# A change to a kernel

A Trainium2 kernel in Tile. Each change is traced through the code before it is run; then its result is given, and at the end why.

## The reference

~~~python
import numpy as np
def setup_inputs():
    num_nodes, num_edges, dim = 4096, 65536, 128
    src = np.random.randint(0, num_nodes, size=num_edges)
    dst = np.random.randint(0, num_nodes, size=num_edges)
    return {
        "node_features": np.random.randn(num_nodes, dim).astype(np.float32),
        "edge_index_src": src.astype(np.int32),
        "edge_index_dst": dst.astype(np.int32),
    }
def reference(node_features: np.ndarray, edge_index_src: np.ndarray,
              edge_index_dst: np.ndarray) -> np.ndarray:
    num_nodes, dim = node_features.shape
    output = np.zeros((num_nodes, dim), dtype=np.float32)
    for i in range(len(edge_index_src)):
        output[edge_index_dst[i]] += node_features[edge_index_src[i]]
    return output
import numpy as _np_drawn
_drawn = setup_inputs
def setup_inputs():
    _np_drawn.random.seed(219964988)
    return _drawn()
~~~

## The kernel

This version passes the check below.

~~~python
from contextlib import ExitStack
import concourse.bass as bass
import concourse.tile as tile
from concourse import bass_utils, mybir
from concourse._compat import with_exitstack
from concourse.masks import make_identity, make_lower_triangular
P = 128
F32 = mybir.dt.float32
F32R = mybir.dt.float32r
BF16 = mybir.dt.bfloat16
I32 = mybir.dt.int32
U16 = mybir.dt.uint16
OP = mybir.AluOpType
AX = mybir.AxisListType
NB = 32
NCH = 24
NJ = 22
NH = NCH // 2
NQ = NCH // 4
QH = NQ // 2
CODE0 = 0x2000
ROW0 = P + (CODE0 >> 7)
BIG = 4096.0
KG = 8
GROUPS = (4, 4, 8, 8)
STEPS = {0: [(1, 2)], 1: [(1, 2)], 2: [(1, 1)], 3: [(1, 1), (2, 1)], 4: [(2, 2)], 5: [(2, 1)],
         6: [(2, 1)], 7: [(2, 1)], 9: [(2, 1), (3, 1)], 11: [(2, 1)], 12: [(3, 2)], 13: [(3, 1)],
         14: [(3, 1)], 16: [(3, 1)], 18: [(3, 1)], 20: [(3, 1)]}
WIN = ((0, 7, 0, 64), (7, 14, 4, 100), (14, NJ, 20, P))
GE = 2
GB = 6
@with_exitstack
def kernel_body(
    ctx: ExitStack,
    tc: tile.TileContext,
    node_features: bass.AP,
    edge_index_src: bass.AP,
    edge_index_dst: bass.AP,
    out: bass.AP,
):
    nc = tc.nc
    N, D = node_features.shape
    E = edge_index_src.shape[0]
    T = E // P
    src32 = edge_index_src.tensor.reshape([E]).bitcast(I32)
    dst32 = edge_index_dst.tensor.reshape([E]).bitcast(I32)
    cst = ctx.enter_context(tc.tile_pool(name="cst", bufs=1))
    flagp = ctx.enter_context(tc.tile_pool(name="flagp", bufs=1))
    dram = ctx.enter_context(tc.tile_pool(name="dram", bufs=1, space=bass.MemoryType.DRAM))
    fmax = flagp.tile([P, 16], F32, name="fmax")
    flag_i = flagp.tile([1, 1], I32, name="flag_i")
    x3d = dram.tile([ROW0 + N, 2 * P], F32, name="x3d")
    ident = cst.tile([P, P], F32, name="ident")
    make_identity(nc, ident[:])
    with ExitStack() as fast:
        fast.enter_context(tc.manual_schedule())
        _fast(fast, tc, node_features, src32, dst32, out, ident, fmax, flag_i, x3d, T)
    over = nc.values_load(flag_i[0:1, 0:1], min_val=0, max_val=1)
    with tc.If(over > 0):
        _general(tc, node_features, edge_index_src, edge_index_dst, out, ident)
def _fast(ctx, tc, X, src32, dst32, out, ident, fmax, flag_i, x3d, T):
    nc = tc.nc
    V, S, G, PE = nc.vector, nc.scalar, nc.gpsimd, nc.tensor
    COPY = mybir.ActivationFunctionType.Copy
    RELU = mybir.ActivationFunctionType.Relu
    sb1 = ctx.enter_context(tc.tile_pool(name="sb1", bufs=1))
    sb2 = ctx.enter_context(tc.tile_pool(name="sb2", bufs=2))
    xg = ctx.enter_context(tc.tile_pool(name="xg", bufs=GB))
    ps = ctx.enter_context(tc.tile_pool(name="ps", bufs=2, space=bass.MemoryType.PSUM))
    NT = NCH * NJ
    raw = sb1.tile([P, 5 * NT], I32, name="raw", tag="c1")
    rawd = raw[:, :2 * NT].rearrange("p (t w) -> p t w", w=2)
    raws = raw[:, 2 * NT:4 * NT].rearrange("p (t w) -> p t w", w=2)
    code_i = raw[:, 4 * NT:].bitcast(U16)[:, :NT]
    sblk_i = raw[:, 4 * NT:].bitcast(U16)[:, NT:]
    nc.sync.dma_start(out=rawd[:, :T, :], in_=bass.AP(dst32, 0, [[2 * T, P], [2, T], [1, 2]]))
    nc.scalar.dma_start(out=raws[:, :T, :], in_=bass.AP(src32, 0, [[2 * T, P], [2, T], [1, 2]]))
    V.memset(rawd[:, T:, :], 4096)
    V.memset(raws[:, T:, :], 0)
    NX = 4
    BX = NB // NX
    xf = []
    for i in range(NX):
        xf.append(xg.tile([P, BX, P], F32, name="xf", tag="xg"))
        nc.sync.dma_start(out=xf[i][:], in_=X[i * BX * P:(i + 1) * BX * P, :].rearrange(
            "(s p) f -> p s f", p=P))
    identb = sb1.tile([P, P], BF16, name="identb")
    before = sb1.tile([P, P], BF16, name="before")
    ones = sb1.tile([P, P], BF16, name="ones")
    early = sb1.tile([P, P], BF16, name="early")
    minus = sb1.tile([P, 1], F32, name="minus")
    one = sb1.tile([P, 1], F32, name="one")
    iota = sb1.tile([P, P], U16, name="iota")
    iotas = sb1.tile([P, P], U16, name="iotas")
    V.tensor_copy(out=identb[:], in_=ident[:])
    G.memset(ones[:], 1.0)
    G.affine_select(out=before[:], in_=ones[:], pattern=[[1, P]], base=0,
                    channel_multiplier=-1, compare_op=OP.is_gt, fill=0.0)
    G.affine_select(out=early[:], in_=before[:], pattern=[[1, P]], base=0,
                    channel_multiplier=-1, compare_op=OP.not_equal, fill=BIG)
    G.memset(minus[:], -BIG)
    G.memset(one[:], 1.0)
    G.iota(iota[:], pattern=[[1, P]], base=0, channel_multiplier=0)
    G.iota(iotas[:], pattern=[[1, P]], base=CODE0 >> 7, channel_multiplier=0)
    psi = ps.tile([P, 2, P // 2], I32, name="psi", tag="psi", bufs=1)
    V.tensor_copy(out=psi[:, 0], in_=iota[:].bitcast(I32))
    V.tensor_copy(out=psi[:, 1], in_=iotas[:].bitcast(I32))
    piota, piotas = psi[:, 0].bitcast(U16), psi[:, 1].bitcast(U16)
    p1 = [sb1.tile([P, 2, NJ, P], BF16, name=f"p1{i}", tag=f"t2{i}") for i in range(2)]
    for t in p1:
        for j0, j1, m0, m1 in WIN:
            if m0 > 0:
                G.memset(t[:, :, j0:j1, :m0], 0.0)
            if m1 < P:
                G.memset(t[:, :, j0:j1, m1:], 0.0)
    zero = p1[0][:, 0, :1, 64:]
    zrow = p1[0][:].bitcast(F32)[:, :, :4, 32:]
    for r in (slice(0, P), slice(P, ROW0)):
        for i in range(2):
            nc.sync.dma_start(
                out=x3d[r, i * P:(i + 1) * P].rearrange("p (j m) -> p j m", j=4),
                in_=zrow[:r.stop - r.start, i])
    NL = NJ * 4
    d_lo = raw[:, :2 * NT].bitcast(U16).rearrange("p (t w) -> p t w", w=4)[:, :, 0]
    s_lo = raw[:, 2 * NT:4 * NT].bitcast(U16).rearrange("p (t w) -> p t w", w=4)[:, :, 0]
    kd = sb1.tile([P, NQ, NL, 2], U16, name="kd", tag="K0")
    kb = sb1.tile([P, NQ, NL, 2], BF16, name="kb", tag="K1")
    ka = sb1.tile([P, NQ, NL, 2], U16, name="ka", tag="K2")
    kab = ka[:].bitcast(BF16)
    def by_quad(t):
        return t.rearrange("p (j q l) -> p q j l", q=NQ, l=4)
    def dst_keys(q):
        V.tensor_single_scalar(
            out=kd[:, q].rearrange("p (j l) k -> p j l k", l=4),
            in_=by_quad(d_lo)[:, q, :, :, None].to_broadcast([P, NJ, 4, 2]),
            scalar=7, op=OP.logical_shift_right)
    def codes():
        V.tensor_scalar(out=code_i, in0=s_lo, scalar1=127, scalar2=7,
                        op0=OP.bitwise_and, op1=OP.logical_shift_left)
        V.scalar_tensor_tensor(out=code_i, in0=d_lo, scalar=127, in1=code_i,
                               op0=OP.bitwise_and, op1=OP.bitwise_or)
        V.tensor_single_scalar(out=sblk_i, in_=s_lo, scalar=7, op=OP.logical_shift_right)
        for t, v, bias in ((ka, code_i, CODE0), (kb, sblk_i, 1)):
            for k in range(2):
                S.activation(out=t[:, :, :, k].rearrange("p q (j l) -> p q j l", l=4),
                             in_=by_quad(v), func=COPY, bias=float(bias))
    xr = [sb1.tile([P, NB // 2, 2, P], F32R, name=f"xr{h}") for h in range(2)]
    def x_part(i, v):
        blks = slice(i % 2 * BX, (i % 2 + 1) * BX)
        if v == 0:
            S.copy(out=xr[i // 2][:, blks, 0, :], in_=xf[i][:])
        else:
            for h in range(2):
                bs = slice(i % 2 * BX + h * BX // 2, i % 2 * BX + (h + 1) * BX // 2)
                G.tensor_tensor(out=xr[i // 2][:, bs, 1, :], op=OP.subtract,
                                in0=xf[i][:, h * BX // 2:(h + 1) * BX // 2],
                                in1=xr[i // 2][:, bs, 0, :])
            at = ROW0 + i * BX * P
            nc.sync.dma_start(
                out=x3d[at:at + BX * P, :].rearrange("(s p) w -> p s w", p=P),
                in_=xr[i // 2][:, blks, :, :].rearrange("p s v f -> p s (v f)").bitcast(F32))
    oh1, sums, rank1, v1 = {}, {}, {}, {}
    def onehot(dst, keys2, n, m=P, io=None, m0=0):
        io = (piota if io is None else io)[:, None, m0:m0 + m].to_broadcast([P, n, m])
        V.tensor_tensor(
            out=dst.rearrange("p i (m k) -> p i m k", k=2),
            in0=io.rearrange("p i (m k) -> p i m k", k=2),
            in1=keys2[:, :, None, :].to_broadcast([P, n, m // 2, 2]), op=OP.is_equal)
    def oh1q(q):
        return oh1[q // 2][:, q % 2]
    def oh1s(q):
        if q % 2 == 0:
            oh1[q // 2] = sb1.tile([P, 2, NL, NB], BF16, name="oh1", tag=f"o{q // 2}")
        onehot(oh1q(q), kd[:, q], NL, NB)
        pst = ps.tile([P, 512], F32, name="pst", tag="pso")
        for j in range(NJ):
            PE.matmul(out=pst[:, j:j + 1],
                      lhsT=oh1q(q)[:, 4 * j:4 * j + 4, :].rearrange("p l b -> p (l b)"),
                      rhs=ones[:, :1], start=True, stop=True)
        sums[q] = pst
    def scan(q):
        pst = sums[q]
        sums[q] = sb2.tile([P, NJ], BF16, name="sums")
        V.tensor_tensor_scan(out=sums[q][:], data0=ones[:, :NJ], data1=pst[:, :NJ], initial=0.0,
                             op0=OP.mult, op1=OP.add)
    def counts(q):
        cum = sb1.tile([P, NB, NL], BF16, name="cum", tag=f"c{q % 2}")
        for j0 in range(0, NJ, 4):
            n = min(4, NJ - j0)
            psc = ps.tile([P, 512], F32, name="psc", tag="psA")
            PE.matmul(out=psc[:, :n * P], lhsT=early[:],
                      rhs=oh1q(q)[:, 4 * j0:4 * (j0 + n), :].rearrange("p t b -> p (t b)"),
                      start=True, stop=j0 + n == 1)
            for j in range(max(j0, 1), j0 + n):
                PE.matmul(out=psc[:, (j - j0) * P:(j - j0 + 1) * P],
                          lhsT=sums[q][:, j - 1:j].to_broadcast([P, P]), rhs=identb[:],
                          start=False, stop=j == j0 + n - 1)
            S.activation(out=cum[:, :, 4 * j0:4 * (j0 + n)], func=RELU, bias=minus[:],
                         in_=psc[:, :n * P].rearrange("p (t b) -> p b t", b=NB))
            yield
        psr = ps.tile([P, 512], F32, name="psr", tag="pso")
        for b in range(NB):
            PE.matmul(out=psr[:, :NL], lhsT=identb[:], rhs=cum[:, b, :],
                      start=b == 0, stop=b == NB - 1)
        rank1[q] = sb2.tile([P, 4, NJ, 2], BF16, name="rank1", bufs=3)
        for k in range(2):
            S.copy(out=rank1[q][:, :, :, k], in_=psr[:, :NL].rearrange("p (j l) -> p l j", l=4))
    def count(q, n=99):
        for _ in range(n):
            next(counting[q], None)
    counting = [counts(q) for q in range(NQ)]
    def spread1(q):
        v1[q] = sb1.tile([P, NL, 2, NB], BF16, name="v1", tag=f"A{q % 2}")
        for k, key in ((0, kab), (1, kb[:])):
            V.tensor_tensor(
                out=v1[q][:, :, k, :].rearrange("p t (b k) -> p t b k", k=2),
                in0=oh1q(q).rearrange("p t (b k) -> p t b k", k=2),
                in1=key[:, q, :, None, :].to_broadcast([P, NL, NB // 2, 2]), op=OP.mult)
    def place(q):
        at = (q % 2 * QH + q // 2) * 4
        return slice(at, at + 4)
    sa = sb1.tile([P, NCH, NB], BF16, name="sa")
    sbk = sb1.tile([P, NCH, NB], BF16, name="sbk")
    def move1(q, meanwhile):
        psm = ps.tile([P, 512], F32, name="psm", tag="misc", bufs=1)
        for l in range(4):
            t = p1[l // 2]
            n = len([j for j in range(NJ) if j * NCH + q * 4 + l < T])
            for j0, j1, m0, m1 in WIN:
                j1 = min(j1, n)
                onehot(t[:, l % 2, j0:j1, m0:m1], rank1[q][:, l, j0:j1], j1 - j0, m1 - m0, m0=m0)
            meanwhile(l)
            for j in range(n):
                PE.matmul(out=psm[:, l * 64:(l + 1) * 64], lhsT=t[:, l % 2, j, :],
                          rhs=v1[q][:, 4 * j + l].rearrange("p k b -> p (k b)"),
                          start=j == 0, stop=j == n - 1)
        pv = psm[:, :256].rearrange("p (l k b) -> p l k b", l=4, k=2)
        S.copy(out=sa[:, place(q), :], in_=pv[:, :, 0, :])
        S.copy(out=sbk[:, place(q), :], in_=pv[:, :, 1, :])
    gidx = sb1.tile([P, NCH, KG], I32, name="gidx")
    gkey = sb1.tile([P, NCH, KG, 2], U16, name="gkey")
    gslo = sb1.tile([P, NCH, KG], U16, name="gslo")
    def gather_keys(q):
        cs = place(q)
        code = sa[:, cs, :KG].bitcast(U16)
        V.tensor_single_scalar(out=gslo[:, cs, :], in_=code, scalar=7, op=OP.logical_shift_right)
        V.tensor_single_scalar(out=gkey[:, cs, :, :], scalar=127, op=OP.bitwise_and,
                               in_=code[:, :, :, None].to_broadcast([P, 4, KG, 2]))
        V.scalar_tensor_tensor(out=gidx[:, cs, :], in0=sbk[:, cs, :KG], scalar=float(P),
                               in1=gslo[:, cs, :], op0=OP.mult, op1=OP.add)
    rows, ohg, psg, done = {}, {}, {}, []
    def gather(d, q):
        t = xg.tile([P, 4, 2 * P], F32R, name="rows", tag="xg")
        for l in range(4):
            G.indirect_dma_start(
                out=t[:, l, :], out_offset=None, in_=x3d[:, :],
                in_offset=bass.IndirectOffsetOnAxis(ap=gidx[:, place(q).start + l, d:d + 1],
                                                    axis=0))
        rows[d, q] = t
    def gather_key(d, q):
        oh = sb2.tile([P, 4, P], BF16, name="ohg", bufs=3)
        onehot(oh[:], gkey[:, place(q), d, :], 4)
        ohg[d, q] = sb1.tile([P, 4, P], F32R, name="ohgf", tag=f"K{keyed % 3}")
        S.copy(out=ohg[d, q][:], in_=oh[:])
    def gather_sum(d, q):
        oh = ohg.pop((d, q))
        if q == 0:
            psg[d] = ps.tile([P, 512], F32, name="psg", tag="psg")
        t = rows.pop((d, q))
        for l in range(4):
            PE.matmul(out=psg[d][:, :2 * P], lhsT=oh[:, l, :], rhs=t[:, l, :],
                      start=q == 0 and l == 0, stop=q == NQ - 1 and l == 3)
        if q == NQ - 1:
            evacuate(d, psg.pop(d))
    def evacuate(d, pso):
        res = sb2.tile([P, 2, P], F32, name="res", bufs=3)
        S.copy(out=res[:].rearrange("p v f -> p (v f)"), in_=pso[:, :2 * P])
        done.append((d, res))
    def finish():
        for d, res in done:
            V.tensor_tensor(out=res[:, 0], in0=res[:, 0], in1=res[:, 1], op=OP.add)
            nc.sync.dma_start(out=out[d * P:(d + 1) * P, :], in_=res[:, 0])
        done.clear()
    order = [(d, q) for q in range(NQ) for d in range(GE)]
    order += [(d, q) for d in range(GE, KG) for q in range(NQ)]
    issued, keyed, summed, ready = 0, 0, 0, 0
    def issue(n):
        nonlocal issued
        while issued < min(n, ready):
            gather(*order[issued])
            issued += 1
    def prepare(n):
        nonlocal keyed
        while keyed < min(n, ready):
            gather_key(*order[keyed])
            keyed += 1
    def add_up(n):
        nonlocal summed
        prepare(n)
        while summed < min(n, ready):
            issue(summed + GB)
            gather_sum(*order[summed])
            summed += 1
    def serve(q):
        nonlocal ready
        gather_keys(q)
        ready = GE * (q + 1)
        issue(summed + GB)
    for q in range(3):
        dst_keys(q)
    x_part(0, 0)
    x_part(0, 1)
    oh1s(0)
    x_part(1, 0)
    x_part(1, 1)
    codes()
    oh1s(1)
    scan(0)
    for q in range(3, NQ):
        dst_keys(q)
    count(0, 6)
    scan(1)
    oh1s(2)
    x_part(2, 0)
    x_part(2, 1)
    count(0)
    spread1(0)
    scan(2)
    count(1, 2)
    oh1s(3)
    count(1)
    x_part(3, 0)
    x_part(3, 1)
    def during(q):
        def step(l):
            if l == 0:
                if q + 2 < NQ and q == 0:
                    count(2, 2)
                return
            if l == 1:
                if q + 3 < NQ:
                    scan(q + 3)
                if q >= 2:
                    serve(q - 1)
            if l == 3 and q == 1:
                serve(0)
            if q + 2 < NQ:
                count(q + 2, 2)
        return step
    for q in range(NQ):
        move1(q, during(q))
        if q + 2 < NQ:
            count(q + 2)
        if q + 4 < NQ:
            oh1s(q + 4)
        if q + 1 < NQ:
            spread1(q + 1)
        if q >= 4:
            add_up(2 * q - 6)
    p2 = sb1.tile([P, 2, NCH, P], BF16, name="p2", tag="o2")
    p2b = [p2[:, i] for i in range(2)]
    for t in p2b:
        for h in range(2):
            S.copy(out=t[:, h * NH:(h + 1) * NH, (1 - h) * 64:(2 - h) * 64],
                   in_=zero.to_broadcast([P, NH, 64]))
    first = [KG + sum(GROUPS[:g]) for g in range(len(GROUPS))]
    keys2 = {}
    def pass2(g):
        d0, gd = first[g], GROUPS[g]
        kk = 4 if gd % 4 == 0 else 2
        gk = gd // kk
        shape = [P, NCH, gk, NB, kk]
        W = NB * gd
        T2 = {}
        def flat2(t):
            return t.rearrange("p c i s k -> p c (i s k)")
        def tiles():
            if g == 0:
                both = sb1.tile([P, 2] + shape[1:], BF16, name="vc2", tag="o0")
                T2["v"], T2["c"] = both[:, 0], both[:, 1]
                T2["o"] = sb1.tile(shape, BF16, name="oh2", tag="o1")[:]
            else:
                T2["o"] = sb1.tile(shape, BF16, name="oh2", tag="c0")[:]
                T2["v"] = sb1.tile(shape, BF16, name="v2", tag="c1")[:]
                T2["c"] = sb1.tile(shape, BF16, name="cum2", tag="o1")[:]
        def buckets():
            tiles()
            ds = slice(d0, d0 + gd)
            for s in range(NB):
                V.tensor_single_scalar(
                    out=T2["o"][:, :, :, s, :], scalar=float(s + 1), op=OP.is_equal,
                    in_=sbk[:, :, ds].rearrange("p c (i k) -> p c i k", k=kk))
        def before_all():
            psb = ps.tile([P, 512], F32, name="psb", tag="misc", bufs=1)
            for h in range(2):
                for c in range(NH):
                    PE.matmul(out=psb[:, h * W:(h + 1) * W], lhsT=before[:],
                              rhs=flat2(T2["o"])[:, h * NH + c], start=c == 0, stop=c == NH - 1)
            for h in range(2):
                S.copy(out=flat2(T2["c"])[:, h * NH], in_=psb[:, h * W:(h + 1) * W])
        def payloads():
            for i in range(gk):
                V.tensor_tensor(out=T2["v"][:, :, i], in0=T2["o"][:, :, i], op=OP.mult,
                                in1=sa[:, :, None, d0 + kk * i:d0 + kk * i + kk].to_broadcast(
                                    [P, NCH, NB, kk]))
        def running():
            cums = flat2(T2["c"]).rearrange("p (h c) w -> p h c w", h=2)
            ohs2 = flat2(T2["o"]).rearrange("p (h c) w -> p h c w", h=2)
            for c in range(1, NH):
                V.tensor_tensor(out=cums[:, :, c], in0=cums[:, :, c - 1], in1=ohs2[:, :, c - 1],
                                op=OP.add)
        def masked():
            V.tensor_tensor(out=flat2(T2["c"]), in0=flat2(T2["c"]), in1=flat2(T2["o"]), op=OP.mult)
        def ranks():
            psr = ps.tile([P, 512], F32, name="psr2", tag="misc", bufs=1)
            for s in range(NB):
                PE.matmul(out=psr[:, :NCH * gd], lhsT=identb[:],
                          rhs=T2["c"][:, :, :, s, :].rearrange("p c i k -> p (c i) k"),
                          start=s == 0, stop=s == NB - 1)
            T2["r"] = sb2.tile([P, gd, NCH, 2], BF16, name="rank2")
            for k in range(2):
                S.copy(out=T2["r"][:, :, :, k],
                       in_=psr[:, :NCH * gd].rearrange("p (c d) -> p d c", d=gd))
        def permutations(i):
            if i == 0:
                T2["pa"] = sb2.tile([P, gd, NB], BF16, name="pa")
                keys2[g] = [sb2.tile([P, gd, NB, 2], U16, name=n) for n in ("slo2", "dlo2")]
            for d in range(i, i + 2):
                for h in range(2):
                    cs = slice(h * NH, (h + 1) * NH)
                    onehot(p2b[d % 2][:, cs, h * 64:h * 64 + 64], T2["r"][:, d, cs], NH, 64)
        def permuted(i):
            ps2 = ps.tile([P, 512], F32, name="ps2", tag="misc", bufs=1)
            for d in range(i, i + 2):
                for c in range(NCH):
                    PE.matmul(out=ps2[:, d % 2 * NB:(d % 2 + 1) * NB],
                              lhsT=p2b[d % 2][:, c, :], rhs=T2["v"][:, c, d // kk, :, d % kk],
                              start=c == 0, stop=c == NCH - 1)
            S.copy(out=T2["pa"][:, i:i + 2],
                   in_=ps2[:, :2 * NB].rearrange("p (d s) -> p d s", d=2))
        def pair_keys(i):
            pau = T2["pa"][:, i:i + 2].bitcast(U16).rearrange("p d s -> p (d s)")[
                :, :, None].to_broadcast([P, 2 * NB, 2])
            for t, arg, op in zip(keys2[g], (7, 127), (OP.logical_shift_right, OP.bitwise_and)):
                V.tensor_single_scalar(out=t[:, i:i + 2].rearrange("p d s k -> p (d s) k"),
                                       in_=pau, scalar=arg, op=op)
            if i == 0:
                V.tensor_reduce(out=fmax[:, g:g + 1], in_=T2["r"][:, :, :, 0], op=OP.max,
                                axis=AX.XY)
        pairs = [tuple(lambda f=f, i=i: f(i) for f in (permutations, permuted, pair_keys))
                 for i in range(0, gd, 2)]
        return [(buckets, before_all), (payloads,), (running,), (masked, ranks)] + pairs
    def onehots(g, i):
        oh = sb1.tile([P, 2, NB, P], BF16, name="oh", tag=f"t2{(first[g] + i) % 2}")
        for k, io in ((0, piotas), (1, piota)):
            onehot(oh[:, k], keys2[g][k][:, i], NB, io=io)
        return oh[:, 0], oh[:, 1]
    def blocks(k, oh, a):
        psa = ps.tile([P, 512], F32, name="psa", tag="psA")
        for i in range(4):
            s = k * 4 + i
            PE.matmul(out=psa[:, i * P:(i + 1) * P], lhsT=oh[0][:, s, :], rhs=oh[1][:, s, :],
                      start=True, stop=True)
        S.copy(out=a[:, k * 4:k * 4 + 4, :], in_=psa[:].rearrange("p (s m) -> p s m", s=4))
    def product(k, a, pso):
        for s in range(k * 4, k * 4 + 4):
            PE.matmul(out=pso[:, :2 * P], lhsT=a[:, s, :],
                      rhs=xr[s // 16][:, s % 16, :, :].rearrange("p v f -> p (v f)"),
                      start=s == 0, stop=s == NB - 1)
    def flag():
        ng = len(GROUPS)
        full = sb1.tile([P, NCH * NB], BF16, name="full", tag="o0")
        V.tensor_single_scalar(out=full[:], in_=sbk[:].rearrange("p c b -> p (c b)"), scalar=0.5,
                               op=OP.is_gt)
        V.tensor_reduce(out=fmax[:, ng:ng + 1], in_=full[:], op=OP.add, axis=AX.X)
        V.tensor_scalar(out=fmax[:, :ng], in0=fmax[:, :ng], scalar1=63.5, scalar2=float(2 * P * T),
                        op0=OP.is_gt, op1=OP.mult)
        fall = sb1.tile([P, 1], F32, name="fall")
        V.tensor_reduce(out=fall[:], in_=fmax[:, :ng + 1], op=OP.add, axis=AX.X)
        psf = ps.tile([P, 512], F32, name="psf", tag="misc", bufs=1)
        PE.matmul(out=psf[:1, :1], lhsT=fall[:], rhs=one[:], start=True, stop=True)
        V.tensor_single_scalar(out=flag_i[:], in_=psf[:1, :1], scalar=float(P * T),
                               op=OP.not_equal)
    todo = [pass2(g) for g in range(len(GROUPS))]
    def run(fs):
        for f in fs:
            f()
    run(todo[0].pop(0))
    serve(NQ - 1)
    for _ in range(3):
        run(todo[0].pop(0))
    add_up(7)
    vec, mat, keys = todo[0].pop(0)
    vec()
    mat()
    ready = len(order)
    prepare(9)
    keys()
    vec, mat, keys = todo[0].pop(0)
    vec()
    oh = onehots(0, 0)
    mat()
    keys()
    add_up(9)
    prev = None
    pending = []
    n0 = summed
    flat_slots = [(g, i) for g, gd in enumerate(GROUPS) for i in range(gd)]
    slots = len(flat_slots)
    for slot, (g, i) in enumerate(flat_slots):
        n = n0 + (len(order) - n0) * (slot + 1) // slots
        run(pending)
        steps = [todo[pg].pop(0) for pg, k in STEPS.get(slot, ()) for _ in range(k)]
        pending = [f for st in steps for f in st[2:]]
        prepare(n)
        cur = oh
        if slot + 1 < slots:
            oh = onehots(*flat_slots[slot + 1])
        run(st[0] for st in steps)
        finish()
        a = sb1.tile([P, NB, P], F32R, name="a", tag=f"A{slot % 2}")
        pso = ps.tile([P, 512], F32, name="pso", tag="pso")
        for k in range(0, 8, 2):
            blocks(k, cur, a)
            blocks(k + 1, cur, a)
            if prev is not None:
                product(k, prev[1], prev[2])
                product(k + 1, prev[1], prev[2])
        if prev is not None:
            evacuate(prev[0], prev[2])
        run(st[1] for st in steps if len(st) > 1)
        add_up(n)
        prev = (first[g] + i, a, pso)
        if slot == slots - 2:
            flag()
    finish()
    for k in range(8):
        product(k, prev[1], prev[2])
    evacuate(prev[0], prev[2])
    finish()
def _general(tc, X, edge_src, edge_dst, out, ident):
    nc = tc.nc
    N, D = X.shape
    E = edge_src.shape[0]
    with ExitStack() as ctx:
        sb = ctx.enter_context(tc.tile_pool(name="gsb", bufs=1))
        ps = ctx.enter_context(tc.tile_pool(name="gps", bufs=1, space=bass.MemoryType.PSUM))
        strictL = sb.tile([P, P], F32, name="strictL")
        make_lower_triangular(nc, strictL[:], val=1.0, diag=False)
        zt = sb.tile([P, D], F32, name="zt")
        nc.vector.memset(zt[:], 0.0)
        for i in range(N // P):
            nc.gpsimd.dma_start(out=out[i * P:(i + 1) * P, :], in_=zt[:])
        idx = []
        for name, e in (("src", edge_src), ("dst", edge_dst)):
            h = e.tensor.reshape([E]).bitcast(I32)
            idx.append(bass.AP(h, 0, [[2 * P, E // P], [2, P], [1, 1]]))
        with tc.For_i(0, E // P, 1) as j:
            src_col = sb.tile([P, 1], I32, name="src_col")
            dst_col = sb.tile([P, 1], I32, name="dst_col")
            nc.gpsimd.dma_start(out=src_col[:], in_=idx[0][bass.ds(j, 1)].rearrange("o p w -> (o p) w"))
            nc.gpsimd.dma_start(out=dst_col[:], in_=idx[1][bass.ds(j, 1)].rearrange("o p w -> (o p) w"))
            rows = sb.tile([P, D], F32, name="rows")
            nc.gpsimd.indirect_dma_start(
                out=rows[:], out_offset=None, in_=X[:, :],
                in_offset=bass.IndirectOffsetOnAxis(ap=src_col[:, :1], axis=0))
            dst_f = sb.tile([P, 1], F32, name="dst_f")
            nc.vector.tensor_copy(out=dst_f[:], in_=dst_col[:])
            dst_t = ps.tile([P, P], F32, name="dst_t")
            nc.tensor.transpose(out=dst_t[:], in_=dst_f[:].to_broadcast([P, P]), identity=ident[:])
            dst_row = sb.tile([P, P], F32, name="dst_row")
            nc.vector.tensor_copy(out=dst_row[:], in_=dst_t[:])
            same = sb.tile([P, P], F32, name="same")
            nc.vector.tensor_tensor(out=same[:], in0=dst_f[:].to_broadcast([P, P]),
                                    in1=dst_row[:], op=OP.is_equal)
            earlier = sb.tile([P, P], F32, name="earlier")
            nc.vector.tensor_tensor(out=earlier[:], in0=same[:], in1=strictL[:], op=OP.mult)
            cnt = sb.tile([P, 1], F32, name="cnt")
            nc.vector.tensor_reduce(out=cnt[:], in_=earlier[:], op=OP.add, axis=AX.X)
            first = sb.tile([P, 1], F32, name="first")
            nc.vector.tensor_single_scalar(out=first[:], in_=cnt[:], scalar=0.0, op=OP.is_equal)
            sums = ps.tile([P, D], F32, name="sums")
            nc.tensor.matmul(out=sums[:], lhsT=same[:], rhs=rows[:], start=True, stop=True)
            m = sb.tile([P, D], F32, name="m")
            nc.vector.tensor_copy(out=m[:], in_=sums[:])
            use_f = sb.tile([P, 1], F32, name="use_f")
            nc.vector.tensor_scalar(out=use_f[:], in0=dst_f[:], scalar1=float(-N), scalar2=None,
                                    op0=OP.add)
            nc.vector.tensor_scalar(out=use_f[:], in0=use_f[:], scalar1=first[:, :1],
                                    scalar2=float(N), op0=OP.mult, op1=OP.add)
            use = sb.tile([P, 1], I32, name="use")
            nc.vector.tensor_copy(out=use[:], in_=use_f[:])
            nc.gpsimd.indirect_dma_start(
                out=out[:, :], out_offset=bass.IndirectOffsetOnAxis(ap=use[:, :1], axis=0),
                in_=m[:], in_offset=None, compute_op=OP.add, bounds_check=N - 1,
                oob_is_err=False)
_INS = ['node_features', 'edge_index_src', 'edge_index_dst']
_OUTS = [((4096, 128), 'float32')]
def kernel(**inputs):
    import numpy as _np
    import concourse.bacc as _bacc
    import concourse.tile as _tile
    from concourse import mybir as _mybir
    from concourse.bass_utils import run_bass_kernel_spmd as _run
    nc = _bacc.Bacc("TRN2", target_bir_lowering=False, num_devices=1)
    arrays, args = {}, []
    for name in _INS:
        a = _np.ascontiguousarray(inputs[name])
        if a.dtype.kind in "iu":
            a = a.astype(_np.int64)
        arrays[f"in_{name}_dram"] = a
        args.append(nc.dram_tensor(f"in_{name}_dram", a.shape, _mybir.dt.from_np(a.dtype), kind="ExternalInput").ap())
    for i, (shape, dtype) in enumerate(_OUTS):
        dt = _mybir.dt.from_np(_np.dtype(dtype))
        args.append(nc.dram_tensor(f"out_{i}_dram", shape, dt, kind="ExternalOutput").ap())
    with _tile.TileContext(nc) as tc:
        kernel_body(tc, *args)
    r = _run(nc, [arrays], core_ids=[0])
    got = tuple(r.results[0][f"out_{i}_dram"] for i in range(len(_OUTS)))
    return got[0]
~~~

## The check

Each version is built for the chip and then run in the instruction-level simulator with its race detector on. The run must end, and the outputs must be finite and agree with the reference within bounds. A version can fail by a data race, a semaphore race, a deadlock, NaN or inf, wrong values, a read of memory that it has not written, or a refusal by the build. The simulator fills memory that was never written with NaN and refuses most reads of bytes that still belong to an earlier tile. Tile gives a tile its slot at its first write; tiles of one tag take their slots in the order in which the code first writes them, while other ready work may be reordered; a deadlock over slots is found when the kernel is built.

## Change 1, to the kernel above

~~~diff
--- before.py
+++ after.py
@@ -23,7 +23,7 @@
 BIG = 4096.0
 KG = 8
 GROUPS = (4, 4, 8, 8)
-STEPS = {0: [(1, 2)], 1: [(1, 2)], 2: [(1, 1)], 3: [(1, 1), (2, 1)], 4: [(2, 2)], 5: [(2, 1)],
+STEPS = {0: [(1, 1)], 1: [(1, 1)], 2: [(1, 1), (2, 1)], 3: [(2, 1)], 4: [(2, 1)], 5: [(2, 1)],
          6: [(2, 1)], 7: [(2, 1)], 9: [(2, 1), (3, 1)], 11: [(2, 1)], 12: [(3, 2)], 13: [(3, 1)],
          14: [(3, 1)], 16: [(3, 1)], 18: [(3, 1)], 20: [(3, 1)]}
 WIN = ((0, 7, 0, 64), (7, 14, 4, 100), (14, NJ, 20, P))
@@ -102,9 +102,12 @@
     G.memset(one[:], 1.0)
     G.iota(iota[:], pattern=[[1, P]], base=0, channel_multiplier=0)
     G.iota(iotas[:], pattern=[[1, P]], base=CODE0 >> 7, channel_multiplier=0)
-    psi = ps.tile([P, 2, P // 2], I32, name="psi", tag="psi", bufs=1)
+    iota4 = sb1.tile([P, NB, 4], U16, name="iota4")
+    G.iota(iota4[:], pattern=[[1, NB], [0, 4]], base=1, channel_multiplier=0)
+    psi = ps.tile([P, 3, P // 2], I32, name="psi", tag="psi", bufs=1)
     V.tensor_copy(out=psi[:, 0], in_=iota[:].bitcast(I32))
     V.tensor_copy(out=psi[:, 1], in_=iotas[:].bitcast(I32))
+    V.tensor_copy(out=psi[:, 2], in_=iota4[:].rearrange("p s k -> p (s k)").bitcast(I32))
     piota, piotas = psi[:, 0].bitcast(U16), psi[:, 1].bitcast(U16)
     p1 = [sb1.tile([P, 2, NJ, P], BF16, name=f"p1{i}", tag=f"t2{i}") for i in range(2)]
     for t in p1:
@@ -447,8 +450,41 @@
             if i == 0:
                 V.tensor_reduce(out=fmax[:, g:g + 1], in_=T2["r"][:, :, :, 0], op=OP.max,
                                 axis=AX.XY)
+        def buckets4():
+            tiles()
+            V.tensor_tensor(
+                out=T2["o"][:, :, 0], op=OP.is_equal,
+                in0=psi[:, 2].bitcast(U16).rearrange("p (s k) -> p s k", k=4)[
+                    :, None].to_broadcast([P, NCH, NB, 4]),
+                in1=sbk[:, :, None, d0:d0 + 4].to_broadcast([P, NCH, NB, 4]))
+        def column_sums():
+            T2["p"] = ps.tile([P, 512], F32, name="pst2", tag="misc", bufs=1)
+            for c in range(NCH):
+                PE.matmul(out=T2["p"][:, c:c + 1], lhsT=flat2(T2["o"])[:, c], rhs=ones[:, :1],
+                          start=True, stop=True)
+        def sums_to_each():
+            T2["s"] = sb2.tile([P, NCH], BF16, name="sums2")
+            for h in range(2):
+                cs = slice(h * NH, (h + 1) * NH)
+                V.tensor_tensor_scan(out=T2["s"][:, cs], data0=ones[:, :NH], initial=0.0,
+                                     data1=T2["p"][:, cs], op0=OP.mult, op1=OP.add)
+        def counts_ranks():
+            for c0 in range(0, NCH, 4):
+                psc = ps.tile([P, 512], F32, name="psc2", tag="psA")
+                cs = [c for c in range(c0, c0 + 4) if c % NH]
+                PE.matmul(out=psc[:], lhsT=early[:], start=True, stop=False,
+                          rhs=flat2(T2["o"])[:, c0:c0 + 4].rearrange("p c w -> p (c w)"))
+                for c in cs:
+                    PE.matmul(out=psc[:, (c - c0) * P:(c - c0 + 1) * P],
+                              lhsT=T2["s"][:, c - 1:c].to_broadcast([P, P]), rhs=identb[:],
+                              start=False, stop=c == cs[-1])
+                S.activation(out=flat2(T2["c"])[:, c0:c0 + 4].rearrange("p c w -> p (c w)"),
+                             in_=psc[:], func=RELU, bias=minus[:])
+            ranks()
         pairs = [tuple(lambda f=f, i=i: f(i) for f in (permutations, permuted, pair_keys))
                  for i in range(0, gd, 2)]
+        if gd == 4:
+            return [(buckets4, column_sums), (payloads,), (sums_to_each, counts_ranks)] + pairs
         return [(buckets, before_all), (payloads,), (running,), (masked, ranks)] + pairs
     def onehots(g, i):
         oh = sb1.tile([P, 2, NB, P], BF16, name="oh", tag=f"t2{(first[g] + i) % 2}")
@@ -487,21 +523,27 @@
             f()
     run(todo[0].pop(0))
     serve(NQ - 1)
-    for _ in range(3):
-        run(todo[0].pop(0))
-    add_up(7)
+    load0 = todo[0].pop(0)
+    run(todo[0][0][:1])
+    run(load0)
+    run(todo[0].pop(0)[1:])
+    more, load1 = todo[1].pop(0), todo[1].pop(0)
+    run(more[:1])
+    add_up(6)
+    run(load1)
     vec, mat, keys = todo[0].pop(0)
     vec()
     mat()
     ready = len(order)
-    prepare(9)
+    prepare(8)
     keys()
     vec, mat, keys = todo[0].pop(0)
     vec()
     oh = onehots(0, 0)
     mat()
+    run(more[1:])
     keys()
-    add_up(9)
+    add_up(8)
     prev = None
     pending = []
     n0 = summed
~~~

### Trace

1. Hunks in order.
   - `STEPS`: group 1 gets one step in each of slots 0, 1 and 2. Group 2 starts in slot 2.
   - `iota4` (sb1, 256 B) is new, and `psi` grows to `[P, 3, 64]` I32 in its own PSUM bank.
   - New functions `buckets4`, `column_sums`, `sums_to_each` and `counts_ranks` use tags misc and psA and a new sb2 tile `sums2`. Groups with `gd == 4` return 3 steps plus pairs.
   - The prologue before the slot loop is reordered, and its counts change from 7/9/9 to 6/8/8.

2. Is the `psi` operand legal and exact? `psi` is 768 B per partition, under one 2 KiB bank. Banks: psi 1, pso 2, psA 2, misc 1, psg 2, which is 8 of 8. The write is I32, 4 bytes wide. The largest packed pair here is 0x00200020, below 2^24, so exact even if VectorE went through fp32. `G.iota(iota4[:], pattern=[[1, NB], [0, 4]], base=1...)` writes s+1 four times to SBUF, which GpSimd may write. The copy follows it under Tile's dependency tracking.

3. `buckets4`. For gd=4: kk=4, gk=1, W=128. `out=T2["o"][:, :, 0]` is [P,24,32,4]. in0 broadcasts over 24 and in1 `sbk[:, :, None, d0:d0 + 4]` over 32, each with three free dims. One input is PSUM and one SBUF, so the limit of one PSUM tensor input holds. The old comparison was `scalar=float(s + 1)`; s=0 gives 1 and s=31 gives 32, the same. sbk 0 (an empty place) matches none.

4. `column_sums` and the scan. Each of 24 matmuls writes `[:, c:c+1]` with start=True. The Trainium skill's page on PSUM says `first_mm` clears bits over the bank, not data, so earlier columns survive, and none accumulates. Out row w holds the count of column w in chunk c. The scan restarts at c=12 with initial 0.0. About 4 per chunk gives about 48 at the end of a half, exact in BF16.

5. `counts_ranks`. `early[p,m]` is 1 for p<m and BIG on the diagonal, so psc[m,w] is the count on earlier partitions plus 4096 where the own bit is set.
   - c0=0: cs=1,2,3, adding s[0..2].
   - c0=4: cs=4..7, adding s[3..6].
   - c0=12: cs=13,14,15, adding s[12..14].
   - c0=20: cs=20..23, adding s[19..22].

   Each s column goes through `identb` and lands as s[w'] in every row m. The first matmul covers all 512 columns with start=True, so the later ones accumulate. RELU with bias -4096 leaves the rank where the bit is set and 0 elsewhere, which replaces `masked`. Ranks now run chunk first rather than partition first. Is that harmful? Both are bijections per half and column, and one rank drives key and payload placement together. Values are unaffected, and all 24 chunks of `T2["c"]` are written.

6. Misc has one slot: is another misc tile written while `pst2` still awaits its scan? Group 0: `column_sums`, then `serve` (none), then `run(todo[0][0][:1])`, which is `sums_to_each`, then payloads, then `counts_ranks` with `psr2`. No misc tile lies between. Group 1: the second pair's `mat()` (ps2, copied out by ScalarE), then `run(more[1:])` writes pst2. Next come `keys()`, `add_up(8)` and `onehots`, none of which use misc; then slot 0's st[0] scans, before blocks and before st[1]'s `psr2`. Released in time.

7. Step counts. todo[1] has 5 entries: more, load1, slot 0, slot 1, slot 2. todo[2] has 8: slots 2,3,4,5,6,7,9,11. todo[3] has 8: 9, two in 12, 13,14,16,18,20. Unpacking pairs from todo[0] comes after three pops, so two pairs remain. `onehots(1,0)` is emitted in slot 3. Its keys come from slot 1's pair, run as pending at slot 2. `onehots(2,0)` in slot 7 follows the keys run at that slot's start. No use precedes its keys.

8. Tag reuse with earlier starts. Group 1's o takes c0 (last `cum` of q=4, read already); its v takes c1 (q=5, read). Its c takes o1 in slot 0, after group 0's o was last read in payloads and `counts_ranks`. Group 2 in slot 2: o takes c0, whose last reader was slot 0; c takes o1 in `before_all`, last read in `ranks` of slot 0. v takes c1 in slot 3, after `permuted(2)` of group 1 in slot 2. Group 0's v and c share `both`, with separate halves. These all follow code order, so no wait points forward.

9. Gather counts. The `K{keyed % 3}` tags permit 3 keyed but unsummed. summed=4 before; `add_up(6)` keys 4,5; `prepare(8)` keys 6,7; `add_up(8)` drains. In the loop n = 8+40*(slot+1)//24: 9, 11, 13, ..., 48 at slot 23. The largest gap is 2. `res` has 3 bufs: idx 10 ends d=0 in slot 1 and idx 11 ends d=1 in slot 2, so each slot holds at most two with `prev`. `issue(summed + GB)` keeps six rows in six slots.

10. SBUF sum, bytes per partition, padded to 32.
   - sb1: c0, c1 24576; four masks 1024; minus, one 64; iotas 512; iota4 256; t2 pair 32768; K 6336; xr 32768; o0–o2 36864; A pair 32768; sa, sbk 3072; gather indices 1920; fall 32. Sum 172960.
   - sb2: sums 128, rank1 1056, ohg 3072, res 3072, rank2 1536, pa 1024, keys 4096, sums2 128. Sum 14112.
   - xg 6×4096 = 24576; ident, fmax, flag_i 608.

   Total 212256, against about 208 KiB, leaving about 600. The Trainium skill's SBUF page gives that figure as approximate, so some risk remains, yet the growth is only 384 and the sum fits.

11. Engine neighbours. The scan reads pst2 after PE's last column matmul, ScalarE reads psc2 after PE, and PE reads `cum` after ScalarE. All are cross-engine accesses of tracked tiles. Tiles live at the same time hold different banks, and a tile that takes over a slot waits for the last use of the tile before it, so no two engines meet in a bank unordered.

12. Weighing. No fault is found in values, order, slots or shapes. The riskiest new access is group 1's `pst2` held in the single misc slot across the start of the slot loop; it closes at `run(st[0] for st in steps)` in slot 0, ahead of `psr2`. The narrow SBUF margin is the remaining doubt. The forecast is that the version passes.

Verdict before the run: it passes the check (chance of passing: 88 in 100).

### Result

The version passed the check. It also gave the right result on a Trainium2 chip.

## Why change 1 passed

A near version deadlocked:

~~~text
DeadlockException: Deadlock detected!
Tile ps2_1839 (needed by I-1840, InstMatmult from kernel.py::439) is waiting for a slot of tag 'misc' of pool 'ps' (bufs=1); all of that tag's slots are held by pst2_1796.
Tile rows_1908 (needed by I-1911, InstDMACopy from kernel.py::258) is waiting for a slot of tag 'xg' of pool 'xg' (bufs=6); all of that tag's slots are held by rows_1414, rows_1463, rows_1559, rows_1612, rows_1721, rows_1891.
If the tiles on a line above must be live at the same time, raise bufs= for their tag or give some of them another tag.
  line 658, in kernel: with _tile.TileContext(nc) as tc:
~~~

From that version to this one:

~~~diff
--- before.py
+++ after.py
@@ -535,5 +535,4 @@
     vec()
     mat()
-    run(more[1:])
     ready = len(order)
     prepare(8)
@@ -543,4 +542,5 @@
     oh = onehots(0, 0)
     mat()
+    run(more[1:])
     keys()
     add_up(8)
~~~

Pool `ps` gives tag `misc` one slot. `pst2` takes it in `column_sums` and frees it only after `sums_to_each` scans it. For group 1 that scan is `run(st[0] for st in steps)` in slot 0, so no other `misc` tile may be written between. Here `run(more[1:])` follows the second pair's `mat()`, whose `ps2` has been copied out by then. After it come `keys()`, `add_up(8)` and slot 0's work before the scan, none of which writes a `misc` tile; `psr2` follows the scan.

The near version put `run(more[1:])` after the first pair's `mat()`. The second pair's `ps2` was then needed while `pst2` held the slot. The message names this: `ps2_1839`, needed by I-1840, waits on `misc`, held by `pst2_1796`. In code order, VectorE's scan comes after `keys()`, which needs that `ps2`; under `manual_schedule` the cycle likely closes there. The `xg` line (`rows_1908`) is likely a consequence: the matmuls that free `rows` are written after the blocked one.

The deciding rule, one slot per `bufs=1` tag, comes from the code and the message.

The trace in hindsight. The forecast was right, and step 6 decided it: it walked the single `misc` slot from `run(more[1:])` to slot 0's scan. Step 4 is false in "About 4 per chunk gives about 48": 65536 edges over 32×32 block pairs are 64 on average, so about 2.7 per chunk and 32 per half; still exact in BF16. Step 2's "The largest packed pair here is 0x00200020" holds for `iota4` only; `psi` also carries `iotas`, up to 0x00BF00BE, still below 2^24. The other sums recount, including 212256 bytes. The pass settles step 10's doubt about space: the build accepted it.

To carry over. When a change leaves a PSUM tile of a `bufs=1` tag waiting for a reader in a later stage, list every tile of that tag written between its first write and that last read, in code order.
